# Reordering the initial loads of the second expert-weight slot on the sync queue, and the waits that gate them

A Trainium2 kernel in raw Bass, reviewed for correctness before it was run.

## The reference

~~~python
import math
import jax, jax.numpy as jnp
from jax import lax
import numpy as np
D_MODEL = 1024
BATCH = 1
SEQ = 1024
DEPTH = 1
HEAD_DIM = 64
SWA_Q_HEADS = 8
SWA_KV_HEADS = 2
SWA_GROUP = SWA_Q_HEADS // SWA_KV_HEADS
WINDOW = 128
SWA_BLOCK = 128
DIFF_HEADS = 4
DIFF_QBLOCK = 128
ROPE_THETA = 10000.0
N_EXPERTS = 32
TOP_K = 4
D_FF = D_MODEL
SWIGLU_LIMIT = 7.0
SWIGLU_ALPHA = 1.702
MOE_BLOCK = 128
RMS_EPS = 1e-5
SWA_Q_W = SWA_Q_HEADS * HEAD_DIM
SWA_KV_W = SWA_KV_HEADS * HEAD_DIM
DIFF_QK_W = DIFF_HEADS * 2 * HEAD_DIM
DIFF_V_W = DIFF_HEADS * 2 * HEAD_DIM
IN_SPLITS = (SWA_Q_W, SWA_KV_W, SWA_KV_W, DIFF_QK_W, DIFF_QK_W, DIFF_V_W, D_MODEL, D_MODEL)
IN_WIDTH = sum(IN_SPLITS)
kernel_name = "hybrid_swa_sink_diffattn_gated_moe"
def rms_norm(x, g):
    xf = x.astype(jnp.float32)
    y = xf * lax.rsqrt(jnp.mean(xf * xf, axis=-1, keepdims=True) + RMS_EPS)
    return (y * g.astype(jnp.float32)).astype(x.dtype)
def rope_tables(seq, dim):
    pos = jnp.arange(seq, dtype=jnp.float32)
    inv_freq = ROPE_THETA ** (-jnp.arange(0, dim, 2, dtype=jnp.float32) / dim)
    ang = pos[:, None] * inv_freq[None, :]
    return jnp.cos(ang), jnp.sin(ang)
def apply_rope(x, cos, sin):
    x1, x2 = jnp.split(x.astype(jnp.float32), 2, axis=-1)
    c = cos[None, :, None, :]
    s = sin[None, :, None, :]
    return jnp.concatenate([x1 * c - x2 * s, x2 * c + x1 * s], axis=-1).astype(x.dtype)
def sliding_window_attention(q, k, v, sinks):
    B, S = q.shape[0], q.shape[1]
    nb = S // SWA_BLOCK
    qb = q.reshape(B, nb, SWA_BLOCK, SWA_KV_HEADS, SWA_GROUP, HEAD_DIM)
    kb = k.reshape(B, nb, SWA_BLOCK, SWA_KV_HEADS, HEAD_DIM)
    vb = v.reshape(B, nb, SWA_BLOCK, SWA_KV_HEADS, HEAD_DIM)
    def with_prev(t):
        prev = jnp.pad(t[:, :-1], ((0, 0), (1, 0), (0, 0), (0, 0), (0, 0)))
        return jnp.concatenate([prev, t], axis=2)
    kc, vc = with_prev(kb), with_prev(vb)
    s = jnp.einsum('bnqhgd,bnkhd->bnhgqk', qb, kc).astype(jnp.float32) * (HEAD_DIM ** -0.5)
    qi = jnp.arange(SWA_BLOCK)[:, None] + SWA_BLOCK
    kj = jnp.arange(2 * SWA_BLOCK)[None, :]
    band = (kj <= qi) & (qi - kj < WINDOW)
    has_prev = (jnp.arange(nb)[:, None, None] > 0) | (kj[None] >= SWA_BLOCK)
    mask = band[None] & has_prev
    s = jnp.where(mask[None, :, None, None], s, -jnp.inf)
    sink = sinks.astype(jnp.float32).reshape(SWA_KV_HEADS, SWA_GROUP)
    sink_b = jnp.broadcast_to(sink[None, None, :, :, None, None], s.shape[:-1] + (1,))
    p = jax.nn.softmax(jnp.concatenate([s, sink_b], axis=-1), axis=-1)[..., :-1]
    o = jnp.einsum('bnhgqk,bnkhd->bnqhgd', p.astype(v.dtype), vc)
    return o.reshape(B, S, SWA_Q_W)
def diff_attention(q, k, v, lam):
    B, S = q.shape[0], q.shape[1]
    nb = S // DIFF_QBLOCK
    kpos = jnp.arange(S)
    scale = HEAD_DIM ** -0.5
    def block(i):
        start = i * DIFF_QBLOCK
        qi = lax.dynamic_slice_in_dim(q, start, DIFF_QBLOCK, axis=1)
        s = jnp.einsum('bqhcd,bkhcd->bhcqk', qi, k).astype(jnp.float32) * scale
        qpos = start + jnp.arange(DIFF_QBLOCK)
        causal = kpos[None, :] <= qpos[:, None]
        p = jax.nn.softmax(jnp.where(causal, s, -jnp.inf), axis=-1)
        a = p[:, :, 0] - lam * p[:, :, 1]
        return jnp.einsum('bhqk,bkhe->bqhe', a.astype(v.dtype), v)
    o = lax.map(block, jnp.arange(nb))
    return o.transpose(1, 0, 2, 3, 4).reshape(B, S, DIFF_HEADS, 2 * HEAD_DIM)
def moe_ffn(x, router_w, router_b, w1, b1, w2, b2):
    B, S, D = x.shape
    N = B * S
    xf = x.reshape(N, D)
    logits = (xf @ router_w + router_b).astype(jnp.float32)
    top_vals, top_idx = lax.top_k(logits, TOP_K)
    gates = jax.nn.softmax(top_vals, axis=-1)
    A = N * TOP_K
    flat_e = top_idx.reshape(A).astype(jnp.int32)
    flat_tok = jnp.arange(A, dtype=jnp.int32) // TOP_K
    flat_w = gates.reshape(A)
    order = jnp.argsort(flat_e, stable=True)
    se, stok, sw = flat_e[order], flat_tok[order], flat_w[order]
    counts = jnp.bincount(flat_e, length=N_EXPERTS).astype(jnp.int32)
    padded = (counts + MOE_BLOCK - 1) // MOE_BLOCK * MOE_BLOCK
    grp_start = jnp.cumsum(counts) - counts
    pad_end = jnp.cumsum(padded)
    pad_start = pad_end - padded
    dest = pad_start[se] + jnp.arange(A, dtype=jnp.int32) - grp_start[se]
    n_rows = (-(-A // MOE_BLOCK) + N_EXPERTS) * MOE_BLOCK
    n_blocks = n_rows // MOE_BLOCK
    row_tok = jnp.zeros((n_rows,), jnp.int32).at[dest].set(stok)
    row_w = jnp.zeros((n_rows,), jnp.float32).at[dest].set(sw)
    block_start = jnp.arange(n_blocks, dtype=jnp.int32) * MOE_BLOCK
    block_e = jnp.minimum(jnp.searchsorted(pad_end, block_start, side='right'), N_EXPERTS - 1)
    xb = xf[row_tok].reshape(n_blocks, MOE_BLOCK, D)
    def expert_block(args):
        xblk, e = args
        h = xblk @ w1[e] + b1[e]
        g, u = jnp.split(h, 2, axis=-1)
        g = jnp.minimum(g, SWIGLU_LIMIT)
        u = jnp.clip(u, -SWIGLU_LIMIT, SWIGLU_LIMIT)
        act = g * jax.nn.sigmoid(SWIGLU_ALPHA * g) * (u + 1.0)
        return act @ w2[e] + b2[e]
    yb = lax.map(expert_block, (xb, block_e)).reshape(n_rows, D)
    y = jnp.zeros((N, D), yb.dtype).at[row_tok].add(yb * row_w[:, None].astype(yb.dtype))
    return y.reshape(B, S, D).astype(x.dtype)
def setup_inputs(seed: int = 0) -> dict:
    key = jax.random.key(seed)
    ks = jax.random.split(key, 22)
    n = lambda k, shape, s: jax.random.normal(k, shape, jnp.float32) * s
    L, D, E, F = DEPTH, D_MODEL, N_EXPERTS, D_FF
    return {
        "x": n(ks[0], (BATCH, SEQ, D), 1.0),
        "attn_norm_g": 1.0 + n(ks[1], (L, D), 0.01),
        "w_in": n(ks[2], (L, D, IN_WIDTH), D ** -0.5),
        "b_in": n(ks[3], (L, IN_WIDTH), 0.02),
        "swa_sinks": n(ks[4], (L, SWA_Q_HEADS), 0.5),
        "diff_lambda_q1": n(ks[5], (L, HEAD_DIM), 0.1),
        "diff_lambda_k1": n(ks[6], (L, HEAD_DIM), 0.1),
        "diff_lambda_q2": n(ks[7], (L, HEAD_DIM), 0.1),
        "diff_lambda_k2": n(ks[8], (L, HEAD_DIM), 0.1),
        "diff_subln_g": 1.0 + n(ks[9], (L, 2 * HEAD_DIM), 0.01),
        "w_swa_out": n(ks[10], (L, SWA_Q_W, D), SWA_Q_W ** -0.5),
        "w_diff_out": n(ks[11], (L, DIFF_V_W, D), DIFF_V_W ** -0.5),
        "w_o": n(ks[12], (L, D, D), D ** -0.5),
        "ffn_norm_g": 1.0 + n(ks[13], (L, D), 0.01),
        "router_w": n(ks[14], (L, D, E), D ** -0.5),
        "router_b": n(ks[15], (L, E), 0.01),
        "w1": n(ks[16], (L, E, D, 2 * F), D ** -0.5),
        "b1": n(ks[17], (L, E, 2 * F), 0.01),
        "w2": n(ks[18], (L, E, F, D), F ** -0.5),
        "b2": n(ks[19], (L, E, D), 0.01),
        "final_norm_g": 1.0 + n(ks[20], (D,), 0.01),
    }
def reference(x, attn_norm_g, w_in, b_in, swa_sinks, diff_lambda_q1, diff_lambda_k1,
              diff_lambda_q2, diff_lambda_k2, diff_subln_g, w_swa_out, w_diff_out, w_o,
              ffn_norm_g, router_w, router_b, w1, b1, w2, b2, final_norm_g):
    B, S = x.shape[0], x.shape[1]
    cos, sin = rope_tables(S, HEAD_DIM)
    split_at = [int(i) for i in np.cumsum(IN_SPLITS)[:-1]]
    f32 = jnp.float32
    for l in range(DEPTH):
        h = rms_norm(x, attn_norm_g[l])
        proj = h @ w_in[l] + b_in[l]
        qa, ka, va, qb, kb, vb, ga, gb = jnp.split(proj, split_at, axis=-1)
        qa = apply_rope(qa.reshape(B, S, SWA_Q_HEADS, HEAD_DIM), cos, sin)
        ka = apply_rope(ka.reshape(B, S, SWA_KV_HEADS, HEAD_DIM), cos, sin)
        va = va.reshape(B, S, SWA_KV_HEADS, HEAD_DIM)
        ya = sliding_window_attention(qa, ka, va, swa_sinks[l]) @ w_swa_out[l]
        qb = apply_rope(qb.reshape(B, S, 2 * DIFF_HEADS, HEAD_DIM), cos, sin).reshape(B, S, DIFF_HEADS, 2, HEAD_DIM)
        kb = apply_rope(kb.reshape(B, S, 2 * DIFF_HEADS, HEAD_DIM), cos, sin).reshape(B, S, DIFF_HEADS, 2, HEAD_DIM)
        vb = vb.reshape(B, S, DIFF_HEADS, 2 * HEAD_DIM)
        lam_init = 0.8 - 0.6 * math.exp(-0.3 * l)
        lam = (jnp.exp(jnp.sum(diff_lambda_q1[l].astype(f32) * diff_lambda_k1[l].astype(f32)))
               - jnp.exp(jnp.sum(diff_lambda_q2[l].astype(f32) * diff_lambda_k2[l].astype(f32)))
               + lam_init)
        ob = rms_norm(diff_attention(qb, kb, vb, lam), diff_subln_g[l]) * (1.0 - lam_init)
        yb = ob.reshape(B, S, DIFF_V_W) @ w_diff_out[l]
        mixed = jax.nn.sigmoid(ga) * ya + jax.nn.sigmoid(gb) * yb
        x = x + mixed @ w_o[l]
        x = x + moe_ffn(rms_norm(x, ffn_norm_g[l]), router_w[l], router_b[l], w1[l], b1[l], w2[l], b2[l])
    return rms_norm(x, final_norm_g)
_drawn_inputs = setup_inputs
def setup_inputs(seed=0):
    import zlib
    import numpy as np
    out = dict(_drawn_inputs(seed))
    spreads = {}
    factors = {'swa_sinks': 7.391,
     'diff_lambda_q1': 29.08,
     'diff_subln_g': 7.894,
     'b1': 8.0,
     'b2': 46.537,
     'final_norm_g': 200.0,
     'ffn_norm_g': 2.922,
     'router_b': 8.872}
    for name, (base, spread) in spreads.items():
        noise = np.random.default_rng([zlib.crc32(name.encode()), seed]).standard_normal(out[name].shape)
        drawn = base * np.exp(spread * noise) if base else spread * noise
        out[name] = __import__('jax').numpy.asarray(drawn.astype(out[name].dtype))
    for name, factor in factors.items():
        out[name] = (out[name] * factor).astype(out[name].dtype)
    return out
~~~

## The kernel before

This version passed the check below.

Parts that the change does not touch are left out, as marked.

~~~python
import numpy as np
from contextlib import ExitStack
import concourse.bass as bass
from concourse import mybir
F32 = mybir.dt.float32
BF16 = mybir.dt.bfloat16
I32 = mybir.dt.int32
U32 = mybir.dt.uint32
ALU = mybir.AluOpType
ACT = mybir.ActivationFunctionType
AX = mybir.AxisListType
P = 128
D = 1024
S = 1024
NT = S // P
KD = D // P
HD = 64
SWA_HEADS, SWA_KV = 8, 2
DIFF_HEADS = 4
NEXP, TOPK = 32, 4
FF = 1024
EPS = 1e-5
ATT_SCALE = HD ** -0.5
LAM_INIT = 0.8 - 0.6
NEG = -1.0e30
C_QA, C_KA, C_VA, C_QB, C_KB, C_VB, C_GA, C_GB, C_END = 0, 512, 640, 768, 1280, 1792, 2304, 3328, 4352
NCAT = C_GA
CHUNKS = [(C_QA, 512), (C_KA, 256), (C_QB, 512), (C_KB, 512), (C_VB, 512)]
TURNED_CHUNKS = 4
UNITS = [(kind, i, j) for i in range(NT) for kind, j in [("swa", 0)] + [("diff", j) for j in range(4)]]
NU = len(UNITS)
AHEAD = 4
FILLS = [2] * 15 + [2, 2, 2, 1, 1] * 2 + [2, 2, 1, 1, 1] + [2, 1, 1, 1, 1] + [1, 1, 1, 1, 1]
# ... lines 34 to 53 left out
SLABS = [(d, 0) for d in range(AHEAD)] + [(d, 1) for d in range(AHEAD)] + [(d, br) for d in range(AHEAD, KD) for br in range(2)]
SLOT_OF = [(n + 2, 1) if n < 2 else (n, 2) if n < 4 else (n % 4, n // 4 + 2 * (n % 4 // 2)) for n in range(len(SLABS))]
# ... lines 56 to 64 left out
def program(nc, a):
    with ExitStack() as kept:
        tabs_s = kept.enter_context(nc.sbuf_tensor("tabs_s", [P, 3 * P], F32))
        big = kept.enter_context(nc.sbuf_tensor("big", [P, 6 * 8192], F32))
        x_back = [kept.enter_context(nc.semaphore(f"x_back{t}")) for t in range(NT)]
# ... lines 70 to 73 left out
def attention_half(nc, a, tabs_s, big, x_back):
# ... lines 75 to 78 left out
    with ctx:
        def sb(name, shape, dt=F32):
            return ctx.enter_context(nc.sbuf_tensor(name, shape, dt))
        def sem(name):
            return ctx.enter_context(nc.semaphore(name))
        pair = [ctx.enter_context(nc.psum_tensor(f"pair{i}", [P, 1024], F32)) for i in range(2)]
        bank = [pair[i // 2][:, 512 * (i % 2):512 * (i % 2 + 1)] for i in range(4)]
        bank += [ctx.enter_context(nc.psum_tensor(f"bank{i}", [P, 512], F32))[:, :] for i in range(4, 8)]
# ... lines 87 to 160 left out
        N_FIRST, N_ROPE, N_LATE = 2 * 16, 2 * 16, 10 * 16
        NPROJ = len(CHUNKS) * NT
# ... lines 163 to 681 left out
QB = 32
NG = P // QB
NPAD = 168
NBLOCKS = S * TOPK // QB + NEXP
PAIRS = NBLOCKS // 2
ROWS = S + QB
DG = D // NG
FG = FF // NG
TABROWS = NEXP * S + 6 * QB
W1P, W2P = 8, 4
SWIGLU_LIMIT, SWIGLU_ALPHA = 7.0, 1.702
# ... lines 693 to 704 left out
    f[:, 258] = np.where(first, 4096, np.where(last, -1, p))
    f[:, 259] = np.where(last, 999, -1)
    f[:, 260] = ~last
    f[:, 261] = np.where(last, 1, 2)
    f[:, 262] = p + 1
    f[:, 263] = p
    f[:, 264] = p % 2
    for c in range(2):
        n = p + c * (NPAD - P)
        f[:, 265 + c] = np.where(n % 2, -1 - n // 2, n // 2)
        f[:, 267 + c] = np.where(n % 2, -1, n)
    n = np.arange(NPAD)
    q = np.zeros((32, 3, NPAD), np.float32)
    q[:, 0], q[:, 1] = n % 2, -(n % 2)
    q[:, 2] = np.where(n % 2, -1 - n // 2, n // 2)
    b = np.zeros((P, 257), np.float32)
    b[:, 0:128] = (p[:, None] < p[None, :])
    b[:, 128:257] = 1.0
    n = np.zeros((P, 64), np.int32)
    pay = n[:, 0:64].reshape(P, NT, TOPK, 2)
    pay[:, :, :, 0] = NG * (P * np.arange(NT)[None, :, None] + p[:, None, None])
    tab = np.zeros((TABROWS, 2), np.int32)
    tab[:, 0] = NG * (S + np.arange(TABROWS) % QB)
    return f, q.reshape(32, 3 * NPAD), b, n, tab
def expert_half(nc, a, tabs_s, big, x_back):
    fc, qc, bc, ic, tab0 = expert_constants()
    fc_d = nc.inline_tensor(fc, name="count_table").ap()
    qc_d = nc.inline_tensor(qc, name="turn_table").ap()
    bc_d = nc.inline_tensor(bc, name="order_table").ap()
    ic_d = nc.inline_tensor(ic, name="token_table").ap()
    tab0_d = nc.inline_tensor(tab0, name="unused_slots").ap()
    ident = tabs_s[:, 0:P]
    xn_d = nc.dram_tensor("xn_rows", [ROWS, D], F32, kind="Internal").ap()
    acc_d = nc.dram_tensor("acc_rows", [ROWS, D], F32, kind="Internal").ap()
    tab_d = nc.dram_tensor("slot_rows", [TABROWS, 2], I32, kind="Internal").ap()
    xn_parts = xn_d.rearrange("r (j c) -> (r j) c", j=NG)
    acc_parts = acc_d.rearrange("r (j c) -> (r j) c", j=NG)
    with ExitStack() as ctx:
        def sb(name, shape, dt=F32):
            return ctx.enter_context(nc.sbuf_tensor(name, shape, dt))
        def sem(name):
            return ctx.enter_context(nc.semaphore(name))
        bank = [ctx.enter_context(nc.psum_tensor(f"xbank{i}", [P, 512], F32)) for i in range(8)]
        x2 = region(big, 4).rearrange("p (t n) -> p t n", t=NT)
        mixT = region(big, 1).rearrange("p (k n) -> p k n", k=KD)
        wo_s = region(big, 3).rearrange("p (k n) -> p k n", k=KD)
        slots = big[:, :].rearrange("p (s r k n) -> p s r k n", s=2, r=3, k=4)
        w1k = [[slots[:, b, 0 if k < 4 else 2, k % 4, :] for k in range(KD)] for b in range(2)]
        w2q = [[slots[:, b, 1, q, :].rearrange("p (k n) -> p k n", k=2) for q in range(4)] for b in range(2)]
        w2r = [region(big, 3 * b + 1).rearrange("p (k n) -> p k n", k=KD) for b in range(2)]
        stage, routing = region(big, 5)[:, 0:6 * D], region(big, 5)[:, 6 * D:]
        xn = [stage[:, 0:D], stage[:, D:2 * D]]
        xnT = [stage[:, (2 + n) * D:(3 + n) * D].rearrange("p (k s) -> p k s", k=KD) for n in range(2)]
        g2_b, junk = stage[:, 4 * D:5 * D], stage[:, 5 * D:6 * D]
        lists = stage[0:96, 4 * D:6 * D]
        b1_all, b2_all = region(big, 2)[0:96, 0:2 * FF], region(big, 2)[0:96, 2 * FF:2 * FF + D]
        b1_left, b2_left = region(big, 2)[0:96, 4 * D:6 * D], region(big, 2)[0:96, 6 * D:7 * D]
        taken = [0]
        def rt(n, rows=P):
            at = taken[0]
            taken[0] += n
            assert taken[0] <= 2 * D
            return routing[0:rows, at:at + n]
        b1p = sb("b1p", [96, 2 * FF], BF16)
        b2p = sb("b2p", [96, D], BF16)
        fcs = rt(480)
        bcs = rt(130).bitcast(BF16)[:, 0:257]
        tok = rt(64).bitcast(I32)
        pay = tok[:, 0:64].rearrange("p (t k v) -> p t k v", t=NT, k=TOPK)
        pay_f = tok[:, 0:64].bitcast(F32).rearrange("p (t k v) -> p t k v", t=NT, k=TOPK)
        posi = rt(NT * TOPK).bitcast(I32)
        idx_all = sb("idx_all", [P, NPAD], I32)
        gate_all = sb("gate_all", [P, NPAD])
        row_i = sb("row_i", [P, 2], I32)
        e_all = sb("e_all", [96, NPAD])
        listi = sb("listi", [1, NPAD], I32)
        events = sb("events", [1, 3, NEXP], I32)
        iters_i = sb("iters_i", [P, 1], I32)
        rw_v = rt(KD * NEXP).rearrange("p (k e) -> p k e", k=KD)
        rb_b = rt(NEXP)
        sm = rt(232)
        sm3 = sb("sm3", [P, 32])
        lg = [rt(NEXP) for n in range(2)]
        hot = [rt(TOPK * NEXP).rearrange("p (k e) -> p k e", k=TOPK) for n in range(2)]
        placed = rt(TOPK * NEXP).rearrange("p (k e) -> p k e", k=TOPK)
        row_of = rt(NEXP)
        maskb = rt(NT * NEXP // 2).bitcast(BF16).rearrange("p (t e) -> p t e", t=NT)
        l32 = lists[0:32, :]
        past, turn_q, hot_p = l32[:, 0:NPAD], l32[:, 168:168 + NPAD], l32[:, 336:336 + NPAD]
        over, diag_k, diag_t, more, perm, event_of = (l32[:, 512 + 32 * n:544 + 32 * n] for n in range(6))
        step_e = l32[:, 704:800]
        n_all, odd_last, turn_2, dummy_2, row_2 = (stage[:, 4 * D + 1024 + 4 * n:4 * D + 1026 + 4 * n] for n in range(5))
        l_cols = l32[:, 800:864]
        loop_s = sb("loop_s", [P, 11 * DG])
        part = [loop_s[:, n * DG:(n + 1) * DG] for n in range(11)]
        xg, xT, actT, yrow = part[0:2], part[2:4], part[4:6], part[6:8]
        gl, ul, sg = part[8:11]
        part_e = sb("part_e", [P, 1])
        sel = [sb(f"sel{n}", [96, QB], BF16) for n in range(2)]
        idxg = [sb(f"idxg{n}", [P, 1], I32) for n in range(2)]
        idxs = [sb(f"idxs{n}", [P, 1], I32) for n in range(2)]
        spare = sb("spare", [1, 16])
        iota_e, iota_32e, iota_se = fcs[:, 0:32], fcs[:, 32:64], fcs[:, 64:96]
        upto, ones_f, follow = fcs[0:32, 96:128], fcs[0:32, 128:256], fcs[0:32, 272:304]
        odd_c, back_c, even_c = fcs[:, 264:265], fcs[:, 265:267], fcs[:, 267:269]
        part_c = fcs[:, 256:257]
        key_mul, key_add, time_add, load_mul, load_add, next_c, expert_c = (fcs[0:32, 257 + n:258 + n] for n in range(7))
        turn_c = loop_s[0:32, 8 * DG:8 * DG + 3 * NPAD]
        odd_n, not_odd_n, back_n = (turn_c[:, n * NPAD:(n + 1) * NPAD] for n in range(3))
        raw = part[2][:, 0:2 * 2 * QB].bitcast(I32).rearrange("p (c q v) -> p c q v", c=2, v=2)
        tok_n = part[3][:, 0:2 * QB].rearrange("p (c q) -> p c q", c=2)
        spread = loop_s[:, 4 * DG:4 * DG + 4 * P].rearrange("p (w j q) -> p w j q", w=4, j=NG)
        tri, ones_b, one_b = bcs[:, 0:P], bcs[:, P:2 * P], bcs[:, 256:257]
        eps_c = sm3[:, 0:1]
        ss2, rms2, rstd2 = sm[:, 8:16], sm[:, 16:24], sm[:, 24:32]
        top = sm[:, 32:96].rearrange("p (t k) -> p t k", t=NT)
        topi = sm[:, 96:160].bitcast(U32).rearrange("p (t k) -> p t k", t=NT)
        ex = sm[:, 160:192].rearrange("p (t k) -> p t k", t=NT)
        topf = [sm[:, 192 + 4 * n:196 + 4 * n] for n in range(2)]
        posf = sm[:, 200:204]
        count, key, rank_c, row_c, span_c, in_a, t_a, t_b, t_c, gap_c, late_c, load_c, n_less = (l_cols[:, n:n + 1] for n in range(13))
        nb, nb_e = l_cols[:, 16:17], l_cols[:, 16:18]
        nb_p, ex_p, np_e = l_cols[:, 20:21], l_cols[:, 21:22], l_cols[:, 20:22]
        end_c, n_c, ex_next, ends = l_cols[:, 24:25], l_cols[:, 25:26], l_cols[:, 26:27], l_cols[:, 24:27]
        thr_c, load_e, slot_c = l_cols[:, 28:29], l_cols[:, 29:30], l_cols[:, 30:31]
        root_c = sm[:, 207:208]
        ntop, exs, rexs = sm[:, 208:216], sm[:, 216:224], sm[:, 224:232]
        ss3, rms3, rstd3 = sm3[:, 8:16], sm3[:, 16:24], sm3[:, 24:32]
        const_in, route_in, bias_in = sem("const_in"), sem("route_in"), sem("bias_in")
        setup, order_in, tab_in, zero_out = sem("setup"), sem("order_in"), sem("tab_in"), sem("zero_out")
        xn_out, acc_out = [sem("xn_out0"), sem("xn_out1")], sem("acc_out")
        o_proj, x2_done, bias_split = sem("o_proj"), sem("x2_done"), sem("bias_split")
        rms2_ready, xn_ready, xn_turned, xnT_act, xnT_dve = (sem(n) for n in ("rms2_ready", "xn_ready", "xn_turned", "xnT_act", "xnT_dve"))
        logits_done, top_ready, ex_ready, mask_ready = (sem(n) for n in ("logits_done", "top_ready", "ex_ready", "mask_ready"))
        rank_done, rank_taken, place_ready, tab_out = (sem(n) for n in ("rank_done", "rank_taken", "place_ready", "tab_out"))
        count_done, key_ready, key_done, perm_ready, perm_done, nb_ready, end_done, past_ready, blocks_done = (
            sem(n) for n in ("count_done", "key_ready", "key_done", "perm_ready", "perm_done", "nb_ready", "end_done", "past_ready", "blocks_done"))
        time_ready, time_done, event_ready, event_done, rows_ready, list_ready = (
            sem(n) for n in ("time_ready", "time_done", "event_ready", "event_done", "rows_ready", "list_ready"))
        w1_in, w1_used = [sem(f"w1_in{q}") for q in range(W1P)], [sem(f"w1_used{q}") for q in range(W1P)]
        w2_in, w2_used = [sem(f"w2_in{q}") for q in range(W2P)], [sem(f"w2_used{q}") for q in range(W2P)]
        up_done, y_done = w1_used[W1P - 1], w2_used[W2P - 1]
        xg_in = [sem("xg_in0"), sem("xg_in1")]
        raw_in, spread_ready, spread_turned, idx_ready = sem("raw_in"), sem("spread_ready"), sem("spread_turned"), sem("idx_ready")
        idxg_ready, idxs_ready = sem("idxg_ready"), sem("idxs_ready")
        xT_ready = sem("xT_ready")
        gate_min, up_taken, sig_ready, act_ready, sel_ready = (sem(n) for n in ("gate_min", "up_taken", "sig_ready", "act_ready", "sel_ready"))
        y_taken, rows_added = sem("y_taken"), sem("rows_added")
        gather_go, scatter_go = sem("gather_go"), sem("scatter_go")
        f_g, f_in, f_rms, f_ready, f_out = sem("f_g"), [sem(f"f_in{t}") for t in range(NT)], sem("f_rms"), sem("f_ready"), sem("f_out")
        fin = [x2[:, t, :] for t in range(NT)]
        fin_g, fin_junk = stage[:, 4 * D:5 * D], stage[:, 5 * D:6 * D]
        w1_d = a["w1"][0].rearrange("e (k p) n -> e k p n", p=P)
        w2_d = a["w2"][0].rearrange("e (h k p) n -> e h p k n", p=P, k=2)
        fin_d = a["out"][0].rearrange("(t p) n -> t p n", p=P)
        up_bank, y_bank = [bank[0], bank[1]], [bank[4], bank[5]]
        N_ROUTE = (KD + 2) * 16
        raw_d = tab_d.rearrange("(r q) v -> r (q v)", q=QB)
        def block_iters(eng):
            eng.wait_ge(rows_ready, 1)
            return eng.value_load(iters_i[0:1, 0:1], min_val=NEXP // 2, max_val=PAIRS)
        block = ctx.enter_context(nc.Block())
        @block.sync
        def _(sp):
            sp.dma_start(fcs, fc_d).then_inc(const_in, 16)
            sp.dma_start(turn_c, qc_d).then_inc(const_in, 16)
            sp.dma_start(tok, ic_d).then_inc(const_in, 16)
            for r in range(3):
                sp.dma_start(b1_all[32 * r:32 * r + 32, :], a["b1"][0]).then_inc(bias_in, 16)
                sp.dma_start(b2_all[32 * r:32 * r + 32, :], a["b2"][0]).then_inc(bias_in, 16)
            sp.dma_start(g2_b, a["ffn_norm_g"][0].partition_broadcast(P)).then_inc(route_in, 16)
            rw_d = a["router_w"][0].rearrange("(m b j q) e -> j m b q e", m=2, j=NG, q=QB)
            for k in range(KD):
                sp.dma_start(rw_v[:, k, :], rw_d[k // 2, k % 2]).then_inc(route_in, 16)
            sp.dma_start(rb_b, a["router_b"][0].partition_broadcast(P)).then_inc(route_in, 16)
            sp.dma_start(tab_d, tab0_d).then_inc(tab_in, 16)
            def first_w1(q):
                sp.dma_start(w1k[0][q], w1_d[0, q]).then_inc(w1_in[q], 16)
            for q in range(W1P // 2):
                first_w1(q)
            sp.wait_ge(setup, 2)
            sp.dma_start(xn_d[S:ROWS, :], junk[0:QB, :]).then_inc(zero_out, 16)
            sp.dma_start(acc_d[S:ROWS, :], junk[0:QB, :]).then_inc(zero_out, 16)
            for t in range(NT):
                sp.wait_ge(x2_done, 2 * (t + 1))
                sp.dma_start(acc_d[t * P:(t + 1) * P, :], x2[:, t, :]).then_inc(acc_out, 16)
                sp.wait_ge(xn_ready, t + 1)
                sp.dma_start(xn_d[t * P:(t + 1) * P, :], xn[t % 2]).then_inc(xn_out[t % 2], 16)
                if t == 3:
                    sp.wait_ge(bias_split, 1)
                    for q in range(W1P // 2, W1P):
                        first_w1(q)
            sp.wait_ge(o_proj, 2 * NT)
            for q in range(W2P):
                sp.dma_start(w2q[0][q], w2_d[0, q]).then_inc(w2_in[q], 16)
            def load_last(k):
                sp.wait_ge(w1_in[k], 16)
                sp.dma_start(w1k[1][k], w1_d[NEXP - 1, k]).then_inc(w1_in[k], 16)
            for k in range(4):
                load_last(k)
            sp.wait_ge(xg_in[0], 16)
            for n in range(2):
                sp.wait_ge(xn_out[n], 16 * NT // 2)
            sp.wait_ge(list_ready, 1)
            for k in range(4, KD):
                load_last(k)
            sp.wait_ge(acc_out, 16 * NT)
            sp.wait_ge(rms2_ready, NT)
            sp.wait_ge(xn_ready, NT)
            for q in range(W2P):
                sp.wait_ge(w2_in[q], 16)
                sp.dma_start(w2q[1][q], w2_d[NEXP - 1, q]).then_inc(w2_in[q], 16)
            with sp.Fori(0, NEXP - 1) as j:
                freed = sp.value_load(events[0:1, 0, bass.ds(j, 1)], min_val=1, max_val=NBLOCKS + 1)
                e = sp.value_load(events[0:1, 1, bass.ds(j, 1)], min_val=0, max_val=NEXP - 1)
                slot = sp.value_load(events[0:1, 2, bass.ds(j, 1)], min_val=0, max_val=1)
                for k in range(KD):
                    sp.wait_ge(w1_used[k], freed)
                    sp.wait_ge(w1_in[k], j * 16 + 32)
                    sp.dma_start(slots[:, bass.ds(slot, 1), 0 if k < 4 else 2, k % 4, :].rearrange("p o n -> p (o n)"),
                                 w1_d[bass.ds(e, 1), k].rearrange("o p n -> (o p) n")).then_inc(w1_in[k], 16)
                for q in range(W2P):
                    sp.wait_ge(w2_used[q], freed)
                    sp.wait_ge(w2_in[q], j * 16 + 32)
                    sp.dma_start(slots[:, bass.ds(slot, 1), 1, q, :].rearrange("p o n -> p (o n)").rearrange("p (k n) -> p k n", k=2),
                                 w2_d[bass.ds(e, 1), q].rearrange("o p k n -> (o p) k n")).then_inc(w2_in[q], 16)
            n_iters = block_iters(sp)
            sp.wait_ge(rows_added, n_iters * 32 + 48)
            sp.dma_start(fin_g, a["final_norm_g"].partition_broadcast(P)).then_inc(f_g, 16)
            for t in range(NT):
                sp.dma_start(fin[t], acc_d[t * P:(t + 1) * P, :]).then_inc(f_in[t], 16)
            for t in range(NT):
                sp.wait_ge(f_ready, t + 1)
                sp.dma_start(fin_d[t], fin[t]).then_inc(f_out, 16)
            sp.wait_ge(f_out, 16 * NT)
            for k in range(KD):
                sp.wait_ge(w1_in[k], 16 * (NEXP + 1))
            for q in range(W2P):
                sp.wait_ge(w2_in[q], 16 * (NEXP + 1))
        @block.gpsimd
        def _(pool):
            pool.dma_start(bcs, bc_d).then_inc(order_in, 16)
            pool.wait_ge(const_in, 48)
            pool.wait_ge(tab_in, 16)
            for t in range(NT):
                pool.wait_ge(place_ready, t + 1)
                for k in range(TOPK):
                    at = t * TOPK + k
                    pool.indirect_dma_start(out=tab_d, out_offset=bass.IndirectOffsetOnAxis(ap=posi[:, at:at + 1].bitcast(U32), axis=0),
                                            in_=pay[:, t, k, :], in_offset=None).then_inc(tab_out, 16)
            def gather(n, b, reused):
                if reused:
                    pool.wait_ge(xT_ready, n - 1)
                pool.tensor_copy(idxg[b][:, :], idx_all[:, bass.ds(n, 1)]).then_inc(idxg_ready, 1)
                pool.wait_ge(idxg_ready, n + 1)
                pool.sem_inc(gather_go, 1)
                pool.indirect_dma_start(out=xg[b], out_offset=None, in_=xn_parts,
                                        in_offset=bass.IndirectOffsetOnAxis(ap=idxg[b][:, :].bitcast(U32), axis=0)).then_inc(xg_in[b], 16)
            def scatter(n, b):
                pool.wait_ge(y_taken, n + 3)
                pool.wait_ge(rows_added, n * 16 + 32)
                pool.tensor_copy(idxs[b][:, :], idx_all[:, bass.ds(n, 1)]).then_inc(idxs_ready, 1)
                pool.wait_ge(idxs_ready, n + 1)
                pool.sem_inc(scatter_go, 1)
                pool.indirect_dma_start(out=acc_parts, out_offset=bass.IndirectOffsetOnAxis(ap=idxs[b][:, :].bitcast(U32), axis=0),
                                        in_=yrow[b], in_offset=None, compute_op=ALU.add).then_inc(rows_added, 16)
            for n in range(2):
                pool.dma_start(spare[:, 8 + n:9 + n], eps_c[0:1, :]).then_inc(rows_added, 16)
            pool.wait_ge(zero_out, 32)
            pool.wait_ge(acc_out, 16 * NT)
            for n in range(2):
                pool.wait_ge(xn_out[n], 16 * NT // 2)
            pool.wait_ge(tab_out, 16 * NT * TOPK)
            pool.wait_ge(rows_ready, 1)
            for c in range(2):
                pool.indirect_dma_start(out=raw[:, c].rearrange("p q v -> p (q v)"), out_offset=None, in_=raw_d,
                                        in_offset=bass.IndirectOffsetOnAxis(ap=row_i[:, c:c + 1].bitcast(U32), axis=0)).then_inc(raw_in, 16)
            n_iters = block_iters(pool)
            pool.wait_ge(idx_ready, 1)
            gather(0, 0, False)
            gather(1, 1, False)
            gather(2, 0, True)
            gather(3, 1, True)
            with pool.Fori(0, PAIRS) as i:
                with pool.If(i < n_iters):
                    gather(i * 2 + 4, 0, True)
                    scatter(i * 2, 0)
                    gather(i * 2 + 5, 1, True)
                    scatter(i * 2 + 1, 1)
            scatter(n_iters * 2, 0)
            for n in range(2):
                pool.wait_ge(xg_in[n], n_iters * 16 + 32)
        @block.scalar
        def _(act):
            act.wait_ge(setup, 1)
            def norm_rms(t):
                act.wait_ge(x2_done, 2 * (t + 1))
                if t == 0:
                    act.wait_ge(zero_out, 32)
                act.activation(junk, x2[:, t, :], ACT.Square, accum_out=ss2[:, t:t + 1])
                act.drain()
                act.activation(rms2[:, t:t + 1], ss2[:, t:t + 1], ACT.Sqrt, bias=eps_c, scale=1.0 / D).then_inc(rms2_ready, 1)
            def store_xn(t):
                act.wait_ge(xn_turned, 2 * t + 1)
                if t >= 2:
                    act.wait_ge(logits_done, t - 1)
                act.activation(xnT[t % 2][:, 0:4, :], bank[4 + 2 * (t % 2)][:, :].rearrange("p (k n) -> p k n", k=4), ACT.Copy).then_inc(xnT_act, 1)
            for t in range(NT + 2):
                if t >= 2:
                    act.wait_ge(top_ready, t - 1)
                    act.activation(ex[:, t - 2, :], top[:, t - 2, 0:TOPK], ACT.Exp, bias=ntop[:, t - 2:t - 1],
                                   accum_out=exs[:, t - 2:t - 1]).then_inc(ex_ready, 1)
                    if t < NT:
                        act.activation(root_c, eps_c, ACT.Sqrt)
                if t < NT:
                    norm_rms(t)
                if 1 <= t <= NT:
                    store_xn(t - 1)
            def sigmoid(n):
                act.wait_ge(gate_min, n + 1)
                act.activation(sg, gl, ACT.Sigmoid, scale=SWIGLU_ALPHA).then_inc(sig_ready, 1)
            def weigh_y(n, b):
                act.wait_ge(y_done, n + 1)
                act.wait_ge(rows_added, n * 16 + 16)
                act.activation(yrow[b], y_bank[b][:, 0:DG], ACT.Copy, scale=gate_all[:, bass.ds(n, 1)]).then_inc(y_taken, 1)
            act.sem_inc(y_taken, 2)
            n_iters = block_iters(act)
            act.wait_ge(idx_ready, 1)
            sigmoid(0)
            with act.Fori(0, PAIRS) as i:
                with act.If(i < n_iters):
                    for m in range(2):
                        sigmoid(i * 2 + (m + 1))
                        weigh_y(i * 2 + m, m)
            weigh_y(n_iters * 2, 0)
            for t in range(NT):
                act.wait_ge(f_in[t], 16)
                act.activation(fin_junk, fin[t], ACT.Square, accum_out=ss3[:, t:t + 1])
                act.drain()
                act.activation(rms3[:, t:t + 1], ss3[:, t:t + 1], ACT.Sqrt, bias=eps_c, scale=1.0 / D).then_inc(f_rms, 1)
        @block.vector
        def _(dve):
            dve.memset(eps_c, EPS).then_inc(setup, 1)
            dve.memset(junk[0:QB, :], 0.0).then_inc(setup, 1)
            dve.sem_inc(up_taken, 1)
            def split_bias(whole, left, parts):
                dve.tensor_copy(parts[:, :], whole)
                dve.drain()
                dve.tensor_tensor(left, whole, parts[:, :], ALU.subtract)
                dve.drain()
                dve.tensor_copy(parts[32:64, :], left[32:64, :])
                dve.tensor_copy(parts[64:96, :], left[64:96, :])
                dve.drain()
                dve.tensor_tensor(whole[64:96, :], left[64:96, :], parts[64:96, :], ALU.subtract)
                dve.drain()
                return dve.tensor_copy(parts[64:96, :], whole[64:96, :])
            def residual(t, half):
                if half == 0:
                    dve.wait_ge(x_back[t], 16)
                v = x2[:, t, half * 512:(half + 1) * 512]
                dve.wait_ge(o_proj, 2 * t + half + 1)
                dve.tensor_tensor(v, v, bank[2 + half][:, :], ALU.add).then_inc(x2_done, 1)
            def norm(t):
                if t == 0:
                    dve.wait_ge(route_in, N_ROUTE)
                    dve.wait_ge(const_in, 3 * 16)
                dve.wait_ge(rms2_ready, t + 1)
                dve.reciprocal(rstd2[:, t:t + 1], rms2[:, t:t + 1])
                dve.drain()
                if t >= 2:
                    dve.wait_ge(xn_turned, 2 * (t - 1))
                    dve.wait_ge(xn_out[t % 2], 16 * (t // 2))
                for j in range(NG):
                    ins = dve.scalar_tensor_tensor(out=xn[t % 2][:, j * DG:(j + 1) * DG].rearrange("p (k q) -> p k q", q=QB),
                                                   in0=x2[:, t, :].rearrange("p (k j q) -> p j k q", j=NG, q=QB)[:, j],
                                                   scalar=rstd2[:, t:t + 1], in1=g2_b.rearrange("p (k j q) -> p j k q", j=NG, q=QB)[:, j],
                                                   op0=ALU.mult, op1=ALU.mult)
                ins.then_inc(xn_ready, 1)
            def store_xn(t):
                dve.wait_ge(xn_turned, 2 * t + 2)
                if t >= 2:
                    dve.wait_ge(logits_done, t - 1)
                dve.tensor_copy(xnT[t % 2][:, 4:8, :], bank[5 + 2 * (t % 2)][:, :].rearrange("p (k n) -> p k n", k=4)).then_inc(xnT_dve, 1)
            def best(t):
                dve.wait_ge(logits_done, t + 1)
                dve.tensor_tensor(lg[t % 2][:, :], bank[t % 2][:, 0:NEXP], rb_b[:, :], ALU.add)
                dve.drain()
                dve.max(top[:, t, :], lg[t % 2][:, :])
                dve.drain()
                dve.max_index(topi[:, t, :], top[:, t, :], lg[t % 2][:, :])
                dve.tensor_scalar(ntop[:, t:t + 1], top[:, t, 0:1], -1.0, None, ALU.mult)
                dve.drain()
                dve.tensor_copy(topf[t % 2], topi[:, t, 0:TOPK]).then_inc(top_ready, 1)
                dve.drain()
                dve.tensor_tensor(hot[t % 2][:, :, :], iota_e.unsqueeze(1).to_broadcast([P, TOPK, NEXP]),
                                  topf[t % 2].unsqueeze(2).to_broadcast([P, TOPK, NEXP]), ALU.is_equal)
                dve.drain()
                with nc.allow_low_precision(reason="counts of 0 and 1"):
                    dve.tensor_reduce(maskb[:, t, :], hot[t % 2][:, :, :].rearrange("p k e -> p e k"), AX.X, ALU.add).then_inc(mask_ready, 1)
            def place(t):
                dve.wait_ge(rank_done, t + 1)
                dve.tensor_tensor(row_of, bank[t % 2][:, 64:64 + NEXP], iota_se, ALU.add).then_inc(rank_taken, 1)
                dve.wait_ge(ex_ready, t + 1)
                dve.reciprocal(rexs[:, t:t + 1], exs[:, t:t + 1])
                dve.drain()
                dve.tensor_tensor(placed[:, :, :], hot[t % 2][:, :, :], row_of[:, :].unsqueeze(1).to_broadcast([P, TOPK, NEXP]), ALU.mult)
                dve.tensor_scalar(pay_f[:, t, :, 1], ex[:, t, :], rexs[:, t:t + 1], None, ALU.mult)
                dve.drain()
                dve.tensor_reduce(posf, placed[:, :, :], AX.X, ALU.add)
                dve.drain()
                dve.tensor_copy(posi[:, t * TOPK:(t + 1) * TOPK], posf).then_inc(place_ready, 1)
                dve.drain()
            dve.wait_ge(bias_in, 6 * 16)
# ... lines 1118 to 1208 left out
            dve.drain()
            dve.sem_inc(list_ready, 1)
            dve.wait_ge(raw_in, 32)
            dve.tensor_copy(tok_n, raw[:, :, :, 0])
            for c in range(2):
# ... lines 1214 to 1225 left out
            dve.drain()
            dve.sem_inc(idx_ready, 1)
            def choose(n, b):
                dve.tensor_scalar(sel[b][:, :], e_all[:, bass.ds(n, 1)].to_broadcast([96, QB]), part_e[0:96, :], None, ALU.is_equal).then_inc(sel_ready, 1)
# ... lines 1230 to 1240 left out
            def turn_x(n, b, half):
                dve.wait_ge(xg_in[b], half * 16 + 16)
                if not isinstance(n, int) or n >= 2:
                    dve.wait_ge(up_done, n - 1)
# ... lines 1245 to 1268 left out
        def _(pe):
# ... lines 1270 to 1371 left out
            n_iters = block_iters(pe)
            pe.wait_ge(list_ready, 1)
            pe.wait_ge(xT_ready, 1)
            up(0, 0, 16, range(0, 4))
# ... lines 1376 to 1391 left out
_INS = ["x", "attn_norm_g", "w_in", "b_in", "swa_sinks", "diff_lambda_q1", "diff_lambda_k1", "diff_lambda_q2", "diff_lambda_k2",
        "diff_subln_g", "w_swa_out", "w_diff_out", "w_o", "ffn_norm_g", "router_w", "router_b", "w1", "b1", "w2", "b2", "final_norm_g"]
def kernel(**inputs):
# ... lines 1395 to 1398 left out
    for name in _INS:
        v = np.ascontiguousarray(inputs[name])
        arrays[f"in_{name}"] = v
        args[name] = nc.dram_tensor(f"in_{name}", v.shape, mybir.dt.from_np(v.dtype), kind="ExternalInput").ap()
    args["out"] = nc.dram_tensor("out_rows", (1, S, D), F32, kind="ExternalOutput").ap()
# ... lines 1404 to 1407 left out
~~~

## The change

Before its expert loop, the sync engine fills the second weight slot with expert `NEXP - 1`, into SBUF that the routing phase also uses. The change sends the `w2` pieces first, since they need the normalised rows and the `acc_d` stores to be finished, but not the routing lists. The last four `w1` pieces then wait on the routing phase itself (`raw_in`, `xn_out`, `list_ready`, `idx_ready`) and no longer on the first token gather. The weights should arrive sooner and the sync queue should not stand behind a gather it does not need.

~~~diff
--- before.py
+++ after.py
@@ -901,20 +901,21 @@
                 sp.wait_ge(w1_in[k], 16)
                 sp.dma_start(w1k[1][k], w1_d[NEXP - 1, k]).then_inc(w1_in[k], 16)
             for k in range(4):
                 load_last(k)
-            sp.wait_ge(xg_in[0], 16)
-            for n in range(2):
-                sp.wait_ge(xn_out[n], 16 * NT // 2)
-            sp.wait_ge(list_ready, 1)
-            for k in range(4, KD):
-                load_last(k)
             sp.wait_ge(acc_out, 16 * NT)
             sp.wait_ge(rms2_ready, NT)
             sp.wait_ge(xn_ready, NT)
             for q in range(W2P):
                 sp.wait_ge(w2_in[q], 16)
                 sp.dma_start(w2q[1][q], w2_d[NEXP - 1, q]).then_inc(w2_in[q], 16)
+            sp.wait_ge(raw_in, 32)
+            for n in range(2):
+                sp.wait_ge(xn_out[n], 16 * NT // 2)
+            sp.wait_ge(list_ready, 1)
+            sp.wait_ge(idx_ready, 1)
+            for k in range(4, KD):
+                load_last(k)
             with sp.Fori(0, NEXP - 1) as j:
                 freed = sp.value_load(events[0:1, 0, bass.ds(j, 1)], min_val=1, max_val=NBLOCKS + 1)
                 e = sp.value_load(events[0:1, 1, bass.ds(j, 1)], min_val=0, max_val=NEXP - 1)
                 slot = sp.value_load(events[0:1, 2, bass.ds(j, 1)], min_val=0, max_val=1)
~~~

## The check

The check is the build for the chip, then a run in the instruction-level simulator with its race detector on. The run must end, and the outputs must be finite and agree with the reference within bounds. The ways it can end:

A. it passes
B. a data race: two accesses to the same memory (SBUF, PSUM or DRAM) that nothing orders, a PSUM bank conflict among them
C. a semaphore race: a wait that different increments can meet, or an increment or clear that is not ordered with a wait and can change what the wait sees
D. deadlock or hang: instructions wait on each other for ever, whether the build finds the cycle, the simulator stops, or the run times out
E. NaN or inf turns up in an output or on the way
F. wrong values: finite, but they differ from the reference by more than the check allows
G. a read of memory that was never written or still holds another tile's data, or an access out of bounds
H. the build refuses the kernel: no space, an operand or instruction that the hardware rules do not allow, or a check of the builder such as low-precision accumulation
I. the chip stops the program with an error

## The review, before the run

**Memory map.** `slots` has `s=2, r=3`, so slot 1 lies on regions 3, 4 and 5.
- `w1k[1][0..3]` is region 3 (`wo_s`).
- `w2q[1]` is region 4 (`x2`).
- `w1k[1][4..7]` is region 5: k=4 covers `xn`, k=5 covers `xnT`, k=6 covers `g2_b`, `junk` and `lists`, and k=7 covers `routing`.

**`w2q[1]` over `x2`, now issued before `list_ready`.** This move loses some ordering, so it gets the closest look.
- Region 4 has one routing-phase name, `x2`. Its DVE writer is `residual`; its readers are the `acc_d` stores, the Square on ACT and `norm` on DVE.
- The stores are closed by `sp.wait_ge(acc_out, 16 * NT)`, which is 128 for eight DMAs.
- The eight Squares are closed by `rms2_ready >= 8`; a drain and the Sqrt follow each Square.
- The norms are closed by `xn_ready >= 8`. The increment sits on the last of four `scalar_tensor_tensor` instructions. The `xn_d` store already relies on that increment covering all four quarters.
- `norm(7)` follows `rms2_ready` 8, hence `x2_done` 16, hence every residual and every `x_back`.
- `fin` reuses region 4 only after `rows_added`. The hidden list code would have to use `x2` as scratch to break this, and no declared scratch view points there.

**`w1k[1][4..7]` over region 5, without `xg_in[0]`.** Gather 0 is issued only after `pool.wait_ge(idx_ready, 1)`, so the old wait was mostly an indirect wait on DVE. Each user of the region is checked in turn.
- `xn` is read by the stores; `xn_out[n] >= 64` is kept, four DMAs each.
- `pay` and `posi` are read by 32 indirect DMAs. Pool waits for `tab_out` 512 before issuing the raw reads, so `raw_in >= 32` on SP carries that. DVE also waits for `raw_in` before `idx_ready`.
- `junk` is read by the zero stores. Pool waits for `zero_out` 32 before the raw reads, and ACT waits for it before its first Square.
- ACT's last use is the Exp that raises `ex_ready` to 8, which `place(7)` waits for.
- PE reads of `xnT`, `maskb` and the lists come back through completion semaphores to DVE. The spread operand of the later transposes is in `loop_s` and `ident` is in `tabs_s`.
- DVE may still use `n_all`, `odd_last` and similar names after `list_ready`. The added `idx_ready` wait comes after `dve.drain()`, so it covers them.

Dropping `xg_in[0]` removes only the `idxg` copy and the gather itself from what SP has seen. Those touch `idx_all`, `idxg`, `xn_d` and `xg[0]` in `loop_s`, none of which these loads write. DVE work after `idx_ready` was equally unordered in the old version, because gathers 0 and 1 do not wait for `xT_ready`.

**`events` reads.** `list_ready` and `idx_ready` still come before the `Fori`, so the `value_load`s keep their order.

**Semaphore counts.** Each `w1_in[k]` and `w2_in[q]` is at 16 after expert 0 and 32 after expert 31. Trip j waits for `j*16+32`, and the final wait is 16·33 = 528. `raw_in` is two DMAs of 16, so 32 is the full sum and no partial mix can satisfy it. `idx_ready` gains only a reader.

**Deadlock.** `raw_in` needs Pool, which needs `zero_out`, `acc_out`, `xn_out`, `tab_out` and `rows_ready`. SP issued its share of those earlier. `idx_ready` needs `raw_in` and PE transposes. The old order also withheld the last `w1` pieces and all slot-1 `w2` pieces until after `idx_ready`, so nothing on that path can depend on them.

**Values.** Source expert, destination views and dtypes are unchanged, and PE gates on per-piece counts that keep their meaning.

The place deserving the least trust is the earlier `w2q[1]` load over `x2`, since it no longer has `list_ready` behind it. Its three waits nevertheless cover every visible access.

Chances: A 91%, B 5%, C 1%, D 1%, E 0.3%, F 1%, G 0.4%, H 0.2%, I 0.1%.

Forecast: A.

## The result

The version passed the check. It also gave the right result on a Trainium2 chip.

## An earlier try

An earlier version of this change failed with a data race:

~~~text
RaceCondition: Single-core race (core 0)
WRITE(big) without proper synchronization with prior op READ(big) which is DVE instruction #1040, but this WRITE is only synchronized with DVE instructions through #1035. The current op is SDMA packets on HWDGE queue of SP (qSPDynamicHW) engines 0,1,2,3,4,5,6,7,8,9,10,11,12,13,14,15 (#116 on engine 0).
Prior Instruction I-5615 : DVE TensorTensor out=[dt.float32@loop_s_set+1152:[[2816, 128], [1, 128]]] in=[dt.float32@loop_s_set+800:[[2816, 128], [0, 4], [1, 32]], dt.float32@big_set+47104:[[49152, 128], [1, 4], [0, 32]]] op=AluOpType.add  update:S[spread_ready]++1
Current Instruction I-4458 :  SP DMACopy wait:S[w1_in7]>=16 out=[dt.float32@big_set+47104:[[49152, 128], [1, 2048]]] in=[dt.float32@in_w1_set+66846720:[[2048, 128], [1, 2048]]] queue=qSPDynamicHW mode=Copy oob_is_err=True cce_op=AluOpType.bypass single_packet=False ant_dge_precooked=True  update:S[w1_in7]+=16
~~~

From that version to this one:

~~~diff
--- before.py
+++ after.py
@@ -906,18 +906,19 @@
             sp.wait_ge(rms2_ready, NT)
             sp.wait_ge(xn_ready, NT)
             for q in range(W2P):
                 sp.wait_ge(w2_in[q], 16)
                 sp.dma_start(w2q[1][q], w2_d[NEXP - 1, q]).then_inc(w2_in[q], 16)
             sp.wait_ge(raw_in, 32)
             for n in range(2):
                 sp.wait_ge(xn_out[n], 16 * NT // 2)
             sp.wait_ge(list_ready, 1)
+            sp.wait_ge(idx_ready, 1)
             for k in range(4, KD):
                 load_last(k)
             with sp.Fori(0, NEXP - 1) as j:
                 freed = sp.value_load(events[0:1, 0, bass.ds(j, 1)], min_val=1, max_val=NBLOCKS + 1)
                 e = sp.value_load(events[0:1, 1, bass.ds(j, 1)], min_val=0, max_val=NEXP - 1)
                 slot = sp.value_load(events[0:1, 2, bass.ds(j, 1)], min_val=0, max_val=1)
                 for k in range(KD):
                     sp.wait_ge(w1_used[k], freed)
                     sp.wait_ge(w1_in[k], j * 16 + 32)
~~~

## Which parts matter

Each of these was run through the same check:

- the change without its part at lines 905 to 910 (from `sp.wait_ge(xg_in[0], 16)`) of the kernel before: failed with a data race ("RaceCondition: Single-core race (core 0) / WRITE(big) without proper synchronization with prior op WRITE(big) that updates w1_in4 to 32, but this WRITE only waited on w1_in4 >= 16. Both are SDMA packets (numbered per (queue, engine) ring, over the whole run, in the order their producers registered them): prior is packets on HWDGE queue of SP (qSPDynamicHW) engines 0,1,2,3,4,5,6,7,8,9,10,11,12,13,14,15 (#109 on engine 0); current is packets on HWDGE queue of SP (qSPDynamicHW) engines 0,1,2,3,4,5,6,7,8,9,10,11,12,13,14,15 (#117 on engine 0): same ring (eng")
- the change without its part at lines 917 to 917 (from `with sp.Fori(0, NEXP - 1) as j:`) of the kernel before: read memory that it had not written, or went out of bounds ("RuntimeError: Attempt to read data for sbuf tensor events (id: 18) accessed memory that's potentially conflicting with /   - early (line 81, ")

## Why

**The changed block is the last gate before slot 1 overwrites region 5.** `load_last(4)` to `load_last(7)` write region 5, where the routing phase keeps `stage` and `routing`. The old block waited on `xg_in[0]`. Gather 0 is issued only after `pool.wait_ge(idx_ready, 1)`, so that wait carried DVE's `idx_ready` through Pool and a DMA. The new block drops the gather and waits on `idx_ready` directly.

**`idx_ready` is needed, and the earlier try shows it.** That try had `raw_in`, `xn_out` and `list_ready`, but not `idx_ready`, and it raced.
- The late write goes to `big` column 47104. With regions of 8192 columns that is 5·8192 + 6·1024, the start of `routing`.
- Its source offset 66846720 is 31·1024·2048 + 7·128·2048, so it is `load_last(7)`.
- The first `rt` allocation is `fcs = rt(480)`. The DVE read of four columns there is therefore the head of `iota_e`.
- The read's other input, `loop_s`+800, is `tok_n` for c=1 (768 + 32). Its output, `loop_s`+1152, is `spread[:, 1]` (1024 + 128).

That instruction belongs to the work DVE does after `dve.sem_inc(list_ready, 1)` and `dve.wait_ge(raw_in, 32)`. `raw_in` says that Pool's reads have landed; it says nothing about DVE using them. `list_ready` comes before this work in DVE's code. The detector agrees: the write was ordered only through DVE #1035, and the read was #1040.

In the passing version SP waits for `idx_ready`. DVE raises it after a `dve.drain()` that follows the spread work, so the read of `fcs` is finished.

**The block also orders `events`.** Without the added part before the `Fori`, the run stopped on a read of `events`. SP's `value_load`s then had no `list_ready` or `idx_ready` in front of them. That cut also leaves `w1_in[4..7]` at 16 while trip 0 waits for `j * 16 + 32`. By arithmetic this would hang, but the run stopped first (not run).

**The other left-out part does not test the removed wait.** Keeping the old block beside the new one issues `load_last(4..7)` twice. The second `load_last(4)` again waits for `w1_in[4] >= 16`, while the first raises it to 32, so two writes to the same bytes are unordered. The ring numbers fit: #109 to #116 are four `w1` and four `w2` loads, and #117 is the repeated `load_last(4)`. This shows that, with these waits, each piece must be loaded once, and nothing about `xg_in[0]`.

**Earlier `w2` loads over `x2`.** They now run ahead of `list_ready`. Three waits cover the visible users: `acc_out` 128 for the eight stores, `rms2_ready` 8 for ACT's Squares, and `xn_ready` 8 for DVE's norms, which stand behind every `residual`. The passing run raised no race there.

**Not settled.** No run drops `raw_in`, `xn_out` or `list_ready` alone. DVE waits for `raw_in` and raises `list_ready` before `idx_ready`, and Pool waits for `xn_out` before the raw reads, so some of these may be redundant (not run). No run drops one of the three waits before the `w2` loads. Whether the new order is faster is not shown.

## On a chip

The version gave the right result on a Trainium2 chip, but one correct run does not show that every ordering is forced. In the printed lines, the ordering through `idx_ready` rests on `dve.drain()` standing before `dve.sem_inc(idx_ready, 1)`: the Trainium skill's PSUM page says that an increment on a sequencer instruction alone does not show that earlier engine work is complete, while a drain waits for the engine to go idle. That page puts the increment on the drain itself; here it is a separate instruction after the drain, a form the page does not describe.

## The review in hindsight

The forecast was right. Two steps decided it. The first was that gather 0 follows `idx_ready`, so the old wait "was mostly an indirect wait on DVE". The second was "The added `idx_ready` wait comes after `dve.drain()`, so it covers them." That wait is exactly what separates the passing version from the earlier try. The review also tied `events` to the waits before the `Fori`, as the left-out run confirms.

There are two weak points, neither of which made a conclusion wrong. The review gave `n_all`, `odd_last` and similar names as what DVE may still use after `list_ready`; these lie in the k=6 piece. The proven late read was of `fcs`, at the start of `routing`, in the k=7 piece. The shown lines pointed there: `fcs = rt(480)` is the first allocation in `routing`.

The review also gave the least trust to the early `w2q[1]` load over `x2`. The narrow margin was on `load_last(7)`, where the earlier try shows that the block's other waits do not hold the order without `idx_ready`.

## What to carry to other kernels

When a wait is replaced by one that looks closer to the need, write out everything the old wait implied through other engines, and check that the new waits reach the last reader and the last writer of every byte to be overwritten. A wait for the full count on a DMA's semaphore shows that its data landed, not that a consumer has finished with it or with the constants it uses beside it. When a block is moved, also check what the code after it took from its waits, here the reads of `events`, and that each load is still issued exactly once.
